# A change to a kernel

A Trainium2 kernel in raw Bass. Each change is traced through the code before it is run; then its result is given, and at the end why.

## The inputs

From the reference program:

~~~python
D_MODEL = 1024
BATCH = 1
SEQ = 4096
DEPTH = 1
HEAD_DIM = 64
SB_WIDTH = D_MODEL // 2
SB_HEADS = SB_WIDTH // HEAD_DIM
LRU_WIDTH = D_MODEL // 4
LRU_BLOCKS = LRU_WIDTH // HEAD_DIM
XA_WIDTH = D_MODEL // 4
XA_HEADS = XA_WIDTH // HEAD_DIM
D_MIX = SB_WIDTH + LRU_WIDTH + XA_WIDTH
N_MEM = 256
CONV_WIDTH = 4
LRU_C = 8.0
Q_BLOCK = 128
EPS = 1e-6
IN_SPLITS = (SB_WIDTH, SB_WIDTH, SB_WIDTH, SB_WIDTH, LRU_WIDTH, LRU_WIDTH, XA_WIDTH, XA_WIDTH)
D_IN = 4 * SB_WIDTH + 2 * LRU_WIDTH + 2 * XA_WIDTH
kernel_name = 'hymba_style_stickbreak_rglru_memxattn'
_drawn_inputs = setup_inputs
def setup_inputs(seed: int = 0) -> dict:
    key = jax.random.key(seed)
    ks = jax.random.split(key, 20)
    f32 = jnp.float32
    def gain(k, shape):
        return 1.0 + 0.02 * jax.random.normal(k, shape, f32)
    u = jax.random.uniform(ks[12], (DEPTH, LRU_WIDTH), f32, minval=0.9, maxval=0.999)
    a0 = u ** (1.0 / LRU_C)
    return {
        'x': jax.random.normal(ks[0], (BATCH, SEQ, D_MODEL), f32),
        'mem': jax.random.normal(ks[1], (BATCH, N_MEM, D_MODEL), f32),
        'norm_g': gain(ks[2], (DEPTH, D_MODEL)),
        'w_in': jax.random.normal(ks[3], (DEPTH, D_MODEL, D_IN), f32) * D_MODEL ** -0.5,
        'sb_q_g': gain(ks[4], (DEPTH, HEAD_DIM)),
        'sb_k_g': gain(ks[5], (DEPTH, HEAD_DIM)),
        'conv_w': jax.random.normal(ks[6], (DEPTH, CONV_WIDTH, LRU_WIDTH), f32) * CONV_WIDTH ** -0.5,
        'conv_b': 0.01 * jax.random.normal(ks[7], (DEPTH, LRU_WIDTH), f32),
        'w_rg': jax.random.normal(ks[8], (DEPTH, LRU_BLOCKS, HEAD_DIM, HEAD_DIM), f32) * HEAD_DIM ** -0.5,
        'b_rg': 0.01 * jax.random.normal(ks[9], (DEPTH, LRU_WIDTH), f32),
        'w_ig': jax.random.normal(ks[10], (DEPTH, LRU_BLOCKS, HEAD_DIM, HEAD_DIM), f32) * HEAD_DIM ** -0.5,
        'b_ig': 0.01 * jax.random.normal(ks[11], (DEPTH, LRU_WIDTH), f32),
        'lru_lambda': jnp.log(a0) - jnp.log1p(-a0),
        'xa_q_g': gain(ks[13], (DEPTH, HEAD_DIM)),
        'xa_k_g': gain(ks[14], (DEPTH, HEAD_DIM)),
        'mem_g': gain(ks[15], (DEPTH, D_MODEL)),
        'w_mem_kv': jax.random.normal(ks[16], (DEPTH, D_MODEL, 2 * XA_WIDTH), f32) * D_MODEL ** -0.5,
        'w_out': jax.random.normal(ks[17], (DEPTH, D_MIX, D_MODEL), f32) * D_MIX ** -0.5,
    }
def setup_inputs(seed=0):
    import zlib
    import numpy as np
    out = dict(_drawn_inputs(seed))
    spreads = {}
    factors = {'norm_g': 5.681,
     'sb_q_g': 8.0,
     'sb_k_g': 8.0,
     'conv_b': 12.635,
     'b_rg': 64.0,
     'b_ig': 64.0,
     'xa_q_g': 8.0,
     'xa_k_g': 8.0,
     'mem_g': 8.0}
    for name, (base, spread) in spreads.items():
        noise = np.random.default_rng([zlib.crc32(name.encode()), seed]).standard_normal(out[name].shape)
        drawn = base * np.exp(spread * noise) if base else spread * noise
        out[name] = __import__('jax').numpy.asarray(drawn.astype(out[name].dtype))
    for name, factor in factors.items():
        out[name] = (out[name] * factor).astype(out[name].dtype)
    return out
~~~

## The kernel

This version passes the check below. Parts that the changes do not touch are left out, as marked.

~~~python
from contextlib import ExitStack
import numpy as np
import concourse.bass as bass
from concourse import mybir
F32 = mybir.dt.float32
F16 = mybir.dt.float16
BF16 = mybir.dt.bfloat16
I32 = mybir.dt.int32
U32 = mybir.dt.uint32
ALU = mybir.AluOpType
ACT = mybir.ActivationFunctionType
AX = mybir.AxisListType
RMAX = bass.bass_isa.ReduceOp.max
P = 128
# ... lines 15 to 21 left out
def hybrid_layer(nc, x, mem, norm_g, w_in, sb_q_g, sb_k_g, conv_w, conv_b, w_rg, b_rg, w_ig, b_ig,
                 lru_lambda, xa_q_g, xa_k_g, mem_g, w_mem_kv, w_out, out):
    S, D = x.shape[1], x.shape[2]
    NT = S // P
    KD = D // P
    GC = 512
    HD = sb_q_g.shape[1]
    HS = D // 2 // HD
    HX = D // 4 // HD
    NM = mem.shape[1]
    MT = NM // P
    LW = conv_w.shape[2]
# ... lines 34 to 40 stand in the diff
    ORDER = [G_Q, G_K, G_XA, G_LRU, G_SG, G_V]
    OC = D // GC
# ... lines 43 to 49 left out
    k_kept = nc.dram_tensor("k_kept", (NT, P, HS // 2, P), F32, kind="Internal").ap()
    v_kept = nc.dram_tensor("v_kept", (NT, P, 2, GC), F16, kind="Internal").ap()
    gate_kept = nc.dram_tensor("gate_kept", (NT, P, GC), F32, kind="Internal").ap()
    carry_kept = nc.dram_tensor("carry_kept", (NT, P, HS), F32, kind="Internal").ap()
    ctx = ExitStack()
    with ctx:
        def sb(name, shape, dt=F32):
            return ctx.enter_context(nc.sbuf_tensor(name, shape, dt))
        def sem(name):
# ... lines 59 to 68 stand in the diff
        x_res = sb("x_res", [P, D])
        y_hi = sb("y_hi", [P, KD, P], F16)
        y_lo = sb("y_lo", [P, KD, P], F16)
        q_raw = sb("q_raw", [P, HS, HD])
        k_raw = sb("k_raw", [P, HS, HD])
# ... lines 74 to 80 stand in the diff
        turned = sb("turned", [P, 2, 2 * HB, P], F16)
        turned_f32 = turned[:, :, :, :].rearrange("p a c t -> p (a c t)").bitcast(F32).rearrange("p (c t) -> p c t", t=P)
        squares = turned[:, 0, :, :].rearrange("p c t -> p (c t)").bitcast(F32)
        mk_t = sb("mk_t", [P, HX // 2, NM])
# ... lines 85 to 93 left out
        ident = sb("ident", [P, P])
        restart = sb("restart", [P, HB * SEG], BF16)
# ... lines 96 to 99 left out
        gk = sb("gk", [P, 1])
# ... lines 101 to 119 left out
        ss_m = sb("ss_m", [P, MT * HX])
        rs_m = sb("rs_m", [P, MT * HX])
# ... lines 122 to 127 stand in the diff
        go_on = sb("go_on", [P, 1], I32)
        mx = sb("mx", [P, HX])
        neg_mx = sb("neg_mx", [P, HX])
# ... lines 131 to 147 left out
        bank = [ctx.enter_context(nc.psum_tensor(f"bank{i}", [P, GC], F32)) for i in range(8)]
        PROJ = bank[0:2]
        SCORE = bank[2:4]
# ... lines 151 to 158 stand in the diff
            mixed den_done rden_done gx_done y_mixed y_steps y_scaled turned_y y_hi_done y_lo_done
            x_sq x_rs_mid x_rs x_scaled turned_x x_hi_done x_lo_done out0_read out_ready left_done
            halo""".split()
# ... lines 162 to 164 left out
        x_loaded = sem("x_loaded")
# ... lines 166 to 171 stand in the diff
        kv_loaded = sem("kv_loaded")
# ... lines 173 to 186 left out
        fail_ones = sem("fail_ones")
# ... lines 188 to 201 left out
        def have(eng, signal, tile, each=1, short=0, ahead_of_loop=False):
            if not isinstance(tile, int) or tile >= 0:
                eng.wait_ge(signal, each * (tile + 1) - short)
                if ahead_of_loop or (not isinstance(tile, int) and eng.engine.name in alone):
                    eng.sem_inc(passed, 1)
        def have_dma(eng, signal, tile):
            have(eng, signal, tile, 16)
# ... lines 209 to 212 left out
        def steps(eng, body):
            for n in (-1, 0, 1):
                body(n, n % 2)
            with eng.Fori(1, NT // 2 - 1) as pair:
                body(2 * pair, 0)
# ... lines 218 to 224 stand in the diff
        far_kv = sem("far_kv")
        far_loaded = sem("far_loaded")
        far_stored = sem("far_stored")
# ... lines 228 to 240 stand in the diff
        consts = [0]
        block = ctx.enter_context(nc.Block())
        @block.sync
        def _(sp):
            def load_chunk(c):
                st = STAGE[c]
                before = [b for b in range(c) if STAGE[b] == st]
                if before:
                    sp.wait_ge(w_lo, before[-1] + 1)
                src = w_in_g[ORDER[c]] if c < 6 else w_out_g[c - 6]
                sp.dma_start(stage[st], src).then_inc(stage_loaded[st], 16)
            sp.dma_start(xy[:, :], x_t[0]).then_inc(x_loaded, 16)
# ... lines 253 to 257 left out
            sp.dma_start(mem_raw, mem_v).then_inc(mem_loaded, 16)
            sp.dma_start(mem_gain, mem_g[0:1, :].to_broadcast([P, D])).then_inc(mem_loaded, 16)
            sp.dma_start(kv_raw, w_kv_v).then_inc(kv_loaded, 16)
# ... lines 261 to 269 left out
            for dst, src in loads:
                sp.dma_start(dst, src, allow_slow_non_contiguous=True).then_inc(const_loaded, 16)
            sp.wait_ge(zeroed, 1)
            for dst, src in ((rg_blocks, w_rg), (ig_blocks, w_ig)):
# ... lines 274 to 279 stand in the diff
                for signal in ready:
                    have(sp, signal, tile)
                sp.dma_start(dst[tile], src).then_inc(kept[name], 16)
            def body(n, p):
                X, A, B, C = stages(n)
                q = 1 - p
                if C:
                    sp.dma_start(x_res[:, :], x_t[n - 2]).then_inc(res_loaded, 16)
                if B:
# ... lines 289 to 297 stand in the diff
                    sp.dma_start(xy[:, :], x_t[n + 1]).then_inc(x_loaded, 16)
                if isinstance(n, int) and n == 0:
                    for c in range(3, CH):
                        load_chunk(c)
                if A:
                    have_dma(sp, kept["gate"], n - 1)
# ... lines 304 to 309 stand in the diff
                    have_dma(sp, stored, n - 2)
            steps(sp, body)
            def row(i, w, before, n_steps):
                for dst, src in ((q_t[:, :, :], q_kept[i]), (gate[:, 0, 0:GC], gate_kept[i]),
# ... lines 314 to 321 stand in the diff
                sp.dma_start(out_t[i], x_res[:, :]).then_inc(far_stored, 16)
                have(sp, far_stored, w, 16)
            rest(sp, row)
        @block.gpsimd
        def _(pool):
            pool.memset(ident[:, :], 0.0).then_inc(ident_zero, 1)
# ... lines 328 to 340 stand in the diff
                pool.wait_ge(w_top, c + 1)
# ... lines 342 to 356 left out
            def body(n, p):
                X, A, B, C = stages(n)
                first = isinstance(n, int) and n == 0
                if first:
# ... lines 361 to 363 left out
                        chunk_max(c)
# ... lines 365 to 378 stand in the diff
                    pool.tensor_scalar(rs[:, :], ss[:, :], 1.0 / HD, EPS, ALU.mult, ALU.add).then_inc(s["rs_mid"], 1)
                    have(pool, s["rs_mid"], n)
                    pool.tensor_tensor(rs[:, :], rs[:, :], mhalf_c[:, :].to_broadcast([P, 20]), ALU.pow
# ... lines 382 to 392 left out
                if X:
# ... lines 394 to 397 left out
                    have(pool, s["x_rs_mid"], n + 1)
# ... lines 399 to 404 stand in the diff
            pool.partition_all_reduce(left_all[:, :], left_max[:, :], P, RMAX).then_inc(left_top_all, 1)
        @block.scalar
        def _(act):
# ... lines 408 to 413 left out
            def lru_exp():
                act.wait_ge(lam_abs, 1)
                act.activation(tiny[:, 1, :], tiny[:, 0, :], ACT.Exp, scale=-1.0).then_inc(lam_exp, 1)
            def memory_values(m):
                at = slice(m * HX * HD, (m + 1) * HX * HD)
# ... lines 419 to 421 left out
                act.activation(mk_squares[:, at], SCORE[m][:, 0:HX * HD], ACT.Square).then_inc(m_kv_sq, 1)
            def chunk_high(c):
                act.wait_ge(w_factor, c + 1)
                if c < 6:
# ... lines 426 to 428 left out
                    for k in range(KD):
                        last = act.activation(w_pair[:, g, 0, k, :], stage[STAGE[c]][:, k, :], ACT.Copy,
                                              scale=g_scaled[:, c % 2, k:k + 1])
# ... lines 432 to 435 left out
            def turned_high(signal):
                for b in range(2):
                    last = act.activation(turned[:, 0, 4 * b:4 * b + 4, :], TURN[b][:, :].rearrange("p (c t) -> p c t", t=P),
                                          ACT.Copy, scale=WTOP)
                last.then_inc(signal, 1)
            def body(n, p):
                X, A, B, C = stages(n)
# ... lines 443 to 447 left out
                    chunk_high(1)
# ... lines 449 to 456 stand in the diff
                    act.activation(q_raw[:, :, :], PROJ[0][:, :].rearrange("p (h d) -> p h d", d=HD), ACT.Copy,
                                   scale=unscale[:, G_Q:G_Q + 1])
                    act.activation(squares, PROJ[0][:, :], ACT.Square, scale=unscale[:, G_Q:G_Q + 1]
# ... lines 460 to 477 stand in the diff
                    act.activation(k_raw[:, :, :], PROJ[1][:, :].rearrange("p (h d) -> p h d", d=HD), ACT.Copy,
                                   scale=unscale[:, G_K:G_K + 1])
                    act.activation(squares, PROJ[1][:, :], ACT.Square, scale=unscale[:, G_K:G_K + 1]
                                   ).then_inc(s["k_read"], 1)
                if first:
                    chunk_high(3)
                    for m in range(MT):
# ... lines 485 to 492 stand in the diff
                    have(act, s["y_mixed"], n - 2)
                    u = unscale[:, G_XA:G_XA + 1]
                    act.activation(xq_raw[:, :, :], PROJ[0][:, 0:HX * HD].rearrange("p (h d) -> p h d", d=HD), ACT.Copy,
                                   scale=u)
# ... lines 497 to 501 left out
                if B:
                    have(act, s["gates_done"], n - 1)
                    have(act, s["h_done"], n - 2)
                    for g, (dst, bias) in enumerate(((rec_g, brg), (in_g, big))):
                        for h in range(LH):
                            at = (g * LH + h) * P
# ... lines 508 to 515 left out
                if B:
# ... lines 517 to 519 left out
                    for h in range(LH):
                        act.activation(tanh_l[:, h, :], rec_g[:, h, :], ACT.Tanh, scale=rate[:, h:h + 1])
# ... lines 522 to 528 stand in the diff
                                              bias=neg_mx[:, h:h + 1], scale=ZSCALE, accum_out=den[:, h:h + 1])
                    last.then_inc(s["p_done"], 1)
# ... lines 531 to 535 left out
                if A:
                    have(act, proj_done[3], n)
                    u = unscale[:, G_LRU:G_LRU + 1]
                    act.activation(lx_raw[:, :], PROJ[1][:, 0:LW], ACT.Copy, scale=u)
                    act.activation(gate[:, p, D // 2:D // 2 + LW], PROJ[1][:, LW:GC], ACT.Sigmoid, scale=u
# ... lines 541 to 554 stand in the diff
                    have(act, proj_done[4], n)
# ... lines 556 to 566 stand in the diff
                    have(act, s["turned_p"], n - 1)
                    act.activation(turned_f32[:, 0:4, :], TURN[0][:, :].rearrange("p (c t) -> p c t", t=P), ACT.Copy
# ... lines 569 to 578 left out
            def row(i, w, before, n_steps):
                with act.Fori(0, n_steps) as j:
                    u = before + j
                    have(act, far["scored"], u)
                    for odd in range(2):
                        z = SCORE[odd][:, :].rearrange("p (h s) -> p h s", s=P)
                        act.activation(fail[:, odd::2, 0:P], z, ACT.Sigmoid, scale=-ZSCALE)
                        last = act.activation(take[:, odd::2, 0:P], z, ACT.Sigmoid, scale=ZSCALE)
                    last.then_inc(far["sigmoids"], 1)
                    have(act, far["turned"], u)
                    turned_high(far["t_act"])
                    have(act, far["summed"], u)
                have(act, far_row["turned_y"], w)
                act.activation(y_hi[:, 0:4, :], TURN[0][:, :].rearrange("p (c t) -> p c t", t=P), ACT.Copy
                               ).then_inc(far_row["hi"], 1)
            rest(act, row)
        @block.vector
        def _(dve):
# ... lines 597 to 678 left out
            def memory_keys():
                for m in range(MT):
                    dve.wait_ge(m_kv_sq, m + 1)
                    at = slice(m * HX * HD, (m + 1) * HX * HD)
                    dve.tensor_reduce(ss_m[:, m * HX:(m + 1) * HX], mk_squares[:, at].rearrange("p (h d) -> p h d", d=HD),
                                      AX.X, ALU.add).then_inc(m_kv_sum, 1)
            def memory_keys_norm():
                dve.wait_ge(m_rs, 2)
                heads = mk_raw.rearrange("p (h d) -> p h d", d=HD)
# ... lines 688 to 696 left out
            def turned_low(signal):
                for b in range(2):
                    last = dve.scalar_tensor_tensor(turned[:, 1, 4 * b:4 * b + 4, :],
                                                    TURN[b][:, :].rearrange("p (c t) -> p c t", t=P), WTOP,
                                                    turned[:, 0, 4 * b:4 * b + 4, :], ALU.mult, ALU.subtract)
                last.then_inc(signal, 1)
            def body(n, p):
                X, A, B, C = stages(n)
# ... lines 705 to 714 left out
                if B:
                    have(dve, s["turned_qk"], n - 1)
                    have_dma(dve, kept["q"], n - 2)
                    dve.tensor_scalar(q_t[:, :, :], TURN[0][:, :].rearrange("p (c t) -> p c t", t=P), gq[:, :], None,
                                      ALU.mult).then_inc(s["q_evac"], 1)
# ... lines 720 to 723 left out
                    dve.tensor_copy(conv_in[:, :, TAPS - 1:], SMALL[:, 2 * P:4 * P].rearrange("p (h t) -> p h t", t=P)
                                    ).then_inc(s["xqc_evac"], 1)
# ... lines 726 to 737 left out
                def head_sums(signal, done, at, heads):
                    have(dve, signal, n)
# ... lines 740 to 757 stand in the diff
                                             ALU.mult, ALU.mult).then_inc(done, 1)
                if A:
                    head_sums(s["q_read"], s["q_sum"], 0, HS)
                if first:
# ... lines 762 to 769 stand in the diff
                    next_chunk(3)
                    memory_keys()
                    lru_start()
# ... lines 773 to 783 stand in the diff
                    head_sums(s["xa_read"], s["xq_sum"], 2 * HS, HX)
                    silu(s["xa_read"], s["gate_x"], PROJ[0][:, HX * HD:GC], slice(D - HX * HD, D), G_XA)
# ... lines 786 to 788 left out
                if B:
# ... lines 790 to 795 left out
                    dve.tensor_scalar(neg_mx[:, :], mx[:, :], -ZSCALE, None, ALU.mult).then_inc(s["neg_done"], 1)
# ... lines 797 to 810 left out
                if B:
# ... lines 812 to 816 left out
                    flat = "p h t -> p (h t)"
                    dve.scalar_tensor_tensor(beta[:, :, :].rearrange(flat), tanh_l[:, :, :].rearrange(flat), -2.0,
                                             beta[:, :, :].rearrange(flat), ALU.mult, ALU.mult).then_inc(s["beta_steps"], 1)
# ... lines 820 to 823 left out
                if first:
                    chunk_factor(6)
                    chunk_low(6)
# ... lines 827 to 834 stand in the diff
                    have(dve, s["u_done"], n - 1)
                    for h in range(LH):
# ... lines 837 to 844 stand in the diff
                    if isinstance(n, int) and n < 0:
                        chunk_top(0)
                if B:
# ... lines 848 to 904 left out
            dve.wait_ge(s["left_done"], NT)
# ... lines 906 to 922 stand in the diff
                    dve.tensor_copy(carry[:, 0, :], fail[:, :, 0])
                    dve.tensor_tensor(take[:, :, 0:P], take[:, :, 0:P], fail[:, :, 1:P + 1], ALU.mult
                                      ).then_inc(far["weights"], 1)
# ... lines 926 to 928 left out
                    dve.tensor_tensor(xy[:, 0:GC], xy[:, 0:GC], HEADS[:, :], ALU.add).then_inc(far["added"], 1)
# ... lines 930 to 933 left out
                dve.tensor_reduce(y_max[:, :], xy[:, 0:GC], AX.X, ALU.max, apply_absolute_value=True).then_inc(far_row["steps"], 1)
# ... lines 935 to 943 left out
                dve.tensor_scalar(xy[:, 0:GC], xy[:, 0:GC], y_inv[:, :], TOP, ALU.mult, ALU.mult).then_inc(far_row["scaled"], 1)
                have(dve, far_row["hi"], w)
                dve.tensor_tensor(y_lo[:, 0:4, :], TURN[0][:, :].rearrange("p (k t) -> p k t", t=P), y_hi[:, 0:4, :],
                                  ALU.subtract).then_inc(far_row["lo"], 1)
                have(dve, far_row["products"], w)
                for c in range(OC):
# ... lines 950 to 955 stand in the diff
            pe.wait_ge(const_made, 1)
# ... lines 957 to 985 left out
            def body(n, p):
                X, A, B, C = stages(n)
# ... lines 988 to 1002 left out
                if B:
# ... lines 1004 to 1014 left out
                    for c in range(LH):
# ... lines 1016 to 1043 stand in the diff
                    for h in range(HX):
                        r = slice((h % 2) * HD, (h % 2 + 1) * HD)
                        last = pe.matmul(SCORE[h % 2][:, (h // 2) * NM:(h // 2 + 1) * NM], xq_t[r, h // 2, :],
# ... lines 1047 to 1049 left out
                    for g, blocks in enumerate((rg_blocks, ig_blocks)):
                        for h in range(LH):
                            at = (g * LH + h) * P
# ... lines 1053 to 1066 left out
                def turn_weights(src, signal):
                    for i in range(8):
# ... lines 1069 to 1104 stand in the diff
                    have(pe, s["y_hi_done"], n - 2)
                    have(pe, s["y_lo_done"], n - 2)
# ... lines 1107 to 1133 left out
            def row(i, w, before, n_steps):
                have(pe, far_loaded, w, 64, ahead_of_loop=True)
                with pe.Fori(0, n_steps) as j:
                    u = before + j
                    have(pe, far_kv, u, 32)
# ... lines 1139 to 1145 stand in the diff
                        last = pe.transpose(TURN[h // 4][:, (h % 4) * P:(h % 4 + 1) * P], take[:, h, 0:P], ident[:, :])
                    last.then_inc(far["turned"], 1)
                    have(pe, far["t_act"], u)
                    have(pe, far["t_dve"], u)
                    for h in range(HS):
                        cols = slice(h * HD, (h + 1) * HD)
                        pe.matmul(HEADS[:, cols], turned[:, 0, h, :], v_sb[:, 0, 0, cols], start=True, stop=False)
                        pe.matmul(HEADS[:, cols], turned[:, 0, h, :], v_sb[:, 0, 1, cols], start=False, stop=False)
                        last = pe.matmul(HEADS[:, cols], turned[:, 1, h, :], v_sb[:, 0, 0, cols], start=False, stop=True)
                    last.then_inc(far["summed"], 1)
                    have(pe, far["added"], u)
                have(pe, far_row["scaled"], w)
                for k in range(4):
                    last = pe.transpose(TURN[0][:, k * P:(k + 1) * P], xy[:, k * P:(k + 1) * P], ident[:, :])
                last.then_inc(far_row["turned_y"], 1)
                have(pe, far_row["lo"], w)
                for c in range(OC):
                    for k in range(4):
                        pe.matmul(PROJ[c][:, :], y_hi[:, k, :], wo_pair[:, c, 0, k, :], start=k == 0, stop=False)
                        pe.matmul(PROJ[c][:, :], y_hi[:, k, :], wo_pair[:, c, 1, k, :], start=False, stop=False)
                        last = pe.matmul(PROJ[c][:, :], y_lo[:, k, :], wo_pair[:, c, 0, k, :], start=False, stop=k == 3)
                last.then_inc(far_row["products"], 1)
                have(pe, far_row["result"], w)
# ... lines 1169 to 1185 left out
~~~

## The check

Each version is built for the chip and then run in the instruction-level simulator with its race detector on. The run must end, and the outputs must be finite and agree with the reference within bounds. A version can fail by a data race, a semaphore race, a deadlock, NaN or inf, wrong values, a read of memory that it has not written, or a refusal by the build. The simulator fills memory that was never written with NaN and refuses most reads of bytes that still belong to an earlier tile. The race detector takes semaphore waits and drains, with what follows from them, as order. Queue order serves between TensorE's matmuls and transposes, except in the row-tile case below; on another engine it does not order a compute instruction's write after an earlier compute instruction's read, whatever the distance. It also counts as data races, when nothing orders them, two engines on one PSUM bank and 32-partition quadrant, reads included; two matmuls from different row tiles of one tiling mode into one bank and quadrant; and two Pool instructions in which different Q7 cores both read or both write the same 16 partitions, the cores being counted from each operand's start partition. A wait on an engine's compute instruction covers its earlier compute instructions. Most reads of SBUF or PSUM bytes last written under another tensor's name are refused, padding included.

## Change 1, to the kernel above

~~~diff
--- before.py
+++ after.py
@@ -34,7 +34,8 @@
     LH = LW // P
     TAPS = conv_w.shape[1]
     ZSCALE = HD ** -0.5
-    HW = 2 * P
+    HALF = P // 2
+    HW = P
     SEG = HW + 1
     HB = HS // 2
     G_Q, G_K, G_V, G_SG, G_LRU, G_XA = range(6)
@@ -59,10 +60,13 @@
             return ctx.enter_context(nc.semaphore(name))
         w_pair = sb("w_pair", [P, 6, 2, KD, GC], F16)
         wo_pair = sb("wo_pair", [P, OC, 2, KD, GC], F16)
-        fail_g = sb("fail_and_take", [P, HS * SEG + HS * HW])
+        fail_g = sb("fail_and_take", [P, HS * SEG + HS * HW + HX * NM + 2 * GC])
         fail = fail_g[:, 0:HS * SEG].rearrange("p (h s) -> p h s", s=SEG)
         take = fail_g[:, HS * SEG:HS * SEG + HS * HW].rearrange("p (h s) -> p h s", s=HW)
-        probs = fail[:, 0:HX, 0:NM]
+        at = HS * SEG + HS * HW
+        probs = fail_g[:, at:at + HX * NM].rearrange("p (h m) -> p h m", m=NM)
+        at += HX * NM
+        v_back = fail_g[:, at:at + 2 * GC].bitcast(F16).rearrange("p (b a n) -> p b a n", b=2, a=2)
         xy = sb("xy", [P, D])
         x_hi = sb("x_hi", [P, KD, P], F16)
         x_lo = sb("x_lo", [P, KD, P], F16)
@@ -74,7 +78,7 @@
         xq_raw = sb("xq_raw", [P, HX, HD])
         lx_raw = sb("lx_raw", [P, LW])
         v_sb = sb("v_sb", [P, 2, 2, GC], F16)
-        k_t = sb("k_t", [P, 2, HS // 2, P])
+        k_t = sb("k_t", [P, 2, HS // 2, HALF + P])
         q_t = sb("q_t", [P, HS // 2, P])
         xq_t = sb("xq_t", [P, HX // 2, P])
         gate = sb("gate", [P, 2, D])
@@ -122,6 +126,9 @@
         ss_x = sb("ss_x", [P, 1])
         rs_x = sb("rs_x", [P, 1])
         carry = sb("carry", [P, 2, HS])
+        seen = sb("seen", [P, HALF])
+        done_keys = sb("done_keys", [P, 1])
+        new_keys = sb("new_keys", [P, 1])
         left = sb("left", [P, HS])
         left_max = sb("left_max", [P, 1])
         left_all = sb("left_all", [P, 1])
@@ -151,8 +158,7 @@
         TURN = bank[4:6]
         SMALL = bank[6]
         HEADS = bank[7]
-        names = """turned_qk q_evac k_evac xqc_evac scores0 scores1 sig0 sig1 masked0 masked1 scan0 scan1
-            w0 w1 turned_w0 turned_w1 w0_act w0_dve w1_act w1_dve heads0 heads1
+        names = """turned_qk q_evac k_evac xqc_evac scores sig masked scan w turned_w w_act w_dve heads
             q_read k_read xa_read lru_read sg_read v_hi v_read q_sum k_sum xq_sum rs_mid rs_done normed
             gate_x gate_l gate_sb xa_scores mx_done neg_done p_done turned_p p_act p_dve
             conv gates_done gates_read tanh_done beta_steps ui_done beta_done u_done h_done
@@ -166,6 +172,11 @@
         res_loaded = sem("res_loaded")
         stored = sem("stored")
         kept = {k: sem(k + "_kept") for k in ("q", "k", "v", "gate", "carry")}
+        seen_made = sem("seen_made")
+        seen_copied = sem("seen_copied")
+        restart_copied = sem("restart_copied")
+        v_back_old = sem("v_back_old")
+        v_back_new = sem("v_back_new")
         const_loaded = sem("const_loaded")
         gain_loaded = sem("gain_loaded")
         mem_loaded = sem("mem_loaded")
@@ -218,7 +229,7 @@
                 body(2 * pair + 1, 1)
             for n in range(NT - 2, NT + 2):
                 body(n, n % 2)
-        step_names = "scored sigmoids ends scanned weights turned t_act t_dve summed added".split()
+        step_names = "scored sigmoids cut ends scanned weights turned t_act t_dve summed added fresh".split()
         far = {n: sem("far_" + n) for n in step_names}
         row_names = "zero gated steps scaled turned_y hi lo products result".split()
         far_row = {n: sem("far_row_" + n) for n in row_names}
@@ -228,13 +239,15 @@
         left_top = sem("left_top")
         left_top_all = sem("left_top_all")
         go_on_set = sem("go_on_set")
+        keys_set = sem("keys_set")
         def rest(eng, row):
             eng.wait_ge(go_on_set, 1)
             flag = eng.value_load(go_on[0:1, 0:1])
             with eng.If(flag > 0):
                 with eng.Fori(0, NT // 2 - 1) as r:
-                    row(r + 2, 2 * r, (NT - 1) * r, r + 1)
-                    row(NT - 1 - r, 2 * r + 1, (NT - 1) * r + r + 1, NT - 2 - r)
+                    row(r + 1, 2 * r, NT * r, r + 1)
+                    row(NT - 1 - r, 2 * r + 1, NT * r + r + 1, NT - 1 - r)
+                row(NT // 2, NT - 2, NT * (NT // 2 - 1), NT // 2)
             eng.end_ifs()
         CH = 6 + OC
         STAGE = [0, 1, 2, 0, 1, 2, 1, 2]
@@ -274,6 +287,9 @@
                 for b in range(LW // HD):
                     r = (b % 2) * HD
                     sp.dma_start(dst[r:r + HD, b // 2, r:r + HD], src[0, b]).then_inc(const_loaded, 16)
+            sp.wait_ge(seen_made, 1)
+            sp.dma_start(seen[HALF:P, :], seen[0:HALF, :]).then_inc(seen_copied, 16)
+            sp.dma_start(restart[HALF:P, :], restart[0:HALF, :]).then_inc(restart_copied, 16)
             n_const = 16 * (len(loads) + 2 * (LW // HD))
             consts[0] = n_const
             def keep(name, dst, src, tile, ready):
@@ -289,9 +305,9 @@
                     have_dma(sp, kept["q"], n - 2)
                     have_dma(sp, kept["k"], n - 2)
                     keep("q", q_kept, q_t[:, :, :], n - 1, [s["q_evac"]])
-                    keep("k", k_kept, k_t[:, q, :, :], n - 1, [s["k_evac"]])
+                    keep("k", k_kept, k_t[:, q, :, HALF:], n - 1, [s["k_evac"]])
                     have_dma(sp, kept["carry"], n - 2)
-                    keep("carry", carry_kept, carry[:, q, :], n - 1, [s["w1"]])
+                    keep("carry", carry_kept, carry[:, q, :], n - 1, [s["w"]])
                 if X and not (isinstance(n, int) and n < 0):
                     have(sp, s["turned_y"], n - 2)
                     have(sp, s["turned_x"], n)
@@ -304,6 +320,13 @@
                     have_dma(sp, kept["v"], n - 1)
                     keep("gate", gate_kept, gate[:, p, 0:GC], n, [s["gate_sb"]])
                     keep("v", v_kept, v_sb[:, p, :, :], n, [s["v_read"]])
+                    if isinstance(n, int) and n == 0:
+                        sp.wait_ge(fail_ones, 1)
+                    have(sp, s["heads"], n - 1)
+                    have_dma(sp, v_back_old, n - 1)
+                    have_dma(sp, v_back_new, n - 1)
+                    sp.dma_start(v_back[HALF:P, p, :, :], v_sb[0:HALF, p, :, :]).then_inc(v_back_old, 16)
+                    sp.dma_start(v_back[0:HALF, q, :, :], v_sb[HALF:P, p, :, :]).then_inc(v_back_new, 16)
                 if C:
                     have(sp, s["out_ready"], n - 2)
                     sp.dma_start(out_t[n - 2], x_res[:, :]).then_inc(stored, 16)
@@ -314,8 +337,8 @@
                                  (carry[:, 0, :], carry_kept[i]), (x_res[:, :], out_t[i])):
                     sp.dma_start(dst, src).then_inc(far_loaded, 16)
                 with sp.Fori(0, n_steps) as j:
-                    key = nc.s_assert_within(i - 2 - j, 0, NT - 3)
-                    sp.dma_start(k_t[:, 0, :, :], k_kept[key]).then_inc(far_kv, 16)
+                    key = nc.s_assert_within(i - 1 - j, 0, NT - 2)
+                    sp.dma_start(k_t[:, 0, :, HALF:], k_kept[key]).then_inc(far_kv, 16)
                     sp.dma_start(v_sb[:, 0, :, :], v_kept[key]).then_inc(far_kv, 16)
                     have(sp, far["summed"], before + j)
                 have(sp, far_row["result"], w)
@@ -328,13 +351,18 @@
             pool.memset(rg_blocks[:, :, :], 0.0)
             pool.memset(ig_blocks[:, :, :], 0.0).then_inc(zeroed, 1)
             pool.memset(mhalf_c[:, :], -0.5)
+            pool.memset(seen[:, :], 1.0)
             pool.memset(restart[:, :], 0.0)
-            pool.memset(k_t[:, 1, :, :], 0.0)
-            pool.memset(v_sb[:, 1, :, :], 0.0)
+            pool.memset(k_t[:, 0, :, 0:HALF], 0.0)
             pool.memset(h_sb[:, :, :], 0.0)
             pool.memset(conv_in[:, :, :], 0.0).then_inc(zeroed, 1)
             pool.wait_ge(zeroed, 2)
-            pool.memset(restart[:, :].rearrange("p (h s) -> p h s", s=SEG)[:, :, HW:SEG], 1.0)
+            by_head = restart[:, :].rearrange("p (h s) -> p h s", s=SEG)
+            pool.memset(by_head[:, :, HW:SEG], 1.0)
+            pool.affine_select(out=by_head[:, :, HALF:HW], in_=by_head[:, :, HALF:HW], compare_op=ALU.is_gt, fill=1.0,
+                               base=0, pattern=[[0, HB], [-1, HALF]], channel_multiplier=1)
+            pool.affine_select(out=seen[:, :], in_=seen[:, :], compare_op=ALU.is_gt, fill=0.0, base=0,
+                               pattern=[[-1, HALF]], channel_multiplier=1).then_inc(seen_made, 1)
             pool.affine_select(out=ident[:, :], in_=ident[:, :], compare_op=ALU.not_equal, fill=1.0, base=0,
                                pattern=[[-1, P]], channel_multiplier=1).then_inc(const_made, 1)
             def chunk_max(c):
@@ -365,14 +393,12 @@
                     memory_heads()
                     chunk_max(5)
                 if B:
-                    for half in range(2):
-                        have(pool, s[f"sig{half}"], n - 1)
-                        hs = slice(half * HB, half * HB + HB)
-                        pool.affine_select(out=fail[:, hs, P:HW], in_=fail[:, hs, P:HW], compare_op=ALU.is_gt, fill=1.0,
-                                           base=0, pattern=[[0, HB], [-1, P]], channel_multiplier=1)
-                        pool.affine_select(out=take[:, hs, P:HW], in_=take[:, hs, P:HW], compare_op=ALU.is_gt, fill=0.0,
-                                           base=0, pattern=[[0, HB], [-1, P]], channel_multiplier=1
-                                           ).then_inc(s[f"masked{half}"], 1)
+                    if isinstance(n, int) and n == 1:
+                        pool.wait_ge(seen_copied, 16)
+                    have(pool, s["sig"], n - 1)
+                    pool.tensor_tensor(take[:, :, HALF:], take[:, :, HALF:],
+                                       seen[:, :].unsqueeze(1).to_broadcast([P, HS, HALF]), ALU.mult
+                                       ).then_inc(s["masked"], 1)
                 if A:
                     have(pool, s["xq_sum"], n)
                     have(pool, s["normed"], n - 1)
@@ -399,6 +425,7 @@
                     pool.tensor_tensor(rs_x[:, :], rs_x[:, :], mhalf_c[:, :], ALU.pow).then_inc(s["x_rs"], 1)
                 if first:
                     pool.wait_ge(w_lo, CH)
+                    pool.memset(v_back[0:HALF, 0, :, :], 0.0)
                     pool.memset(fail[:, :, HW:SEG], 1.0).then_inc(fail_ones, 1)
             steps(pool, body)
             pool.wait_ge(left_top, 1)
@@ -449,8 +476,9 @@
                 if B:
                     have(act, s["turned_qk"], n - 1)
                     have_dma(act, kept["k"], n - 2)
-                    act.activation(k_t[:, q, :, :], TURN[1][:, :].rearrange("p (c t) -> p c t", t=P), ACT.Copy,
-                                   scale=gk[:, :]).then_inc(s["k_evac"], 1)
+                    keys = TURN[1][:, :].rearrange("p (c t) -> p c t", t=P)
+                    act.activation(k_t[:, p, :, 0:HALF], keys[:, :, HALF:P], ACT.Copy, scale=gk[:, :])
+                    act.activation(k_t[:, q, :, HALF:], keys, ACT.Copy, scale=gk[:, :]).then_inc(s["k_evac"], 1)
                 if A:
                     have(act, proj_done[0], n)
                     have(act, s["x_sq"], n)
@@ -460,18 +488,15 @@
                                    ).then_inc(s["q_read"], 1)
                 if first:
                     chunk_high(2)
-                def sigmoids(half):
-                    have(act, s[f"scores{half}"], n - 1)
-                    for odd in range(2):
-                        hs = slice(half * HB + odd, half * HB + HB, 2)
-                        z = SCORE[odd][:, :].rearrange("p (h s) -> p h s", s=HW)
-                        act.activation(fail[:, hs, 0:HW], z, ACT.Sigmoid, scale=-ZSCALE)
-                        last = act.activation(take[:, hs, :], z, ACT.Sigmoid, scale=ZSCALE)
-                    last.then_inc(s[f"sig{half}"], 1)
                 if B:
                     if isinstance(n, int) and n == 1:
                         act.wait_ge(fail_ones, 1)
-                    sigmoids(0)
+                    have(act, s["scores"], n - 1)
+                    for odd in range(2):
+                        z = SCORE[odd][:, :].rearrange("p (h s) -> p h s", s=HW)
+                        act.activation(fail[:, odd::2, 0:HW], z, ACT.Sigmoid, scale=-ZSCALE)
+                        last = act.activation(take[:, odd::2, :], z, ACT.Sigmoid, scale=ZSCALE)
+                    last.then_inc(s["sig"], 1)
                 if A:
                     have(act, proj_done[1], n)
                     have(act, s["q_sum"], n)
@@ -485,8 +510,6 @@
                         memory_values(m)
                     lru_exp()
                     chunk_high(4)
-                if B:
-                    sigmoids(1)
                 if A:
                     have(act, proj_done[2], n)
                     have(act, s["k_sum"], n)
@@ -522,7 +545,6 @@
                         last = act.activation(decay[:, h, :], rec_g[:, h, :], ACT.Exp, scale=rate[:, h:h + 1])
                     last.then_inc(s["tanh_done"], 1)
                     have(act, s["neg_done"], n - 1)
-                    have(act, s["w0"], n - 1)
                     have(act, s["rden_done"], n - 2)
                     for h in range(HX):
                         last = act.activation(probs[:, h, :], SCORE[h % 2][:, (h // 2) * NM:(h // 2 + 1) * NM], ACT.Exp,
@@ -541,14 +563,12 @@
                                    ).then_inc(s["lru_read"], 1)
                 if first:
                     chunk_high(6)
-                def weights_high(turned_done, evac_done):
-                    have(act, turned_done, n - 1)
+                if B:
+                    have(act, s["turned_w"], n - 1)
                     have(act, s["xq_sum"], n if A else n - 1)
                     if X:
                         have(act, s["x_sq"], n + 1)
-                    turned_high(evac_done)
-                if B:
-                    weights_high(s["turned_w0"], s["w0_act"])
+                    turned_high(s["w_act"])
                     have(act, s["beta_steps"], n - 1, 3)
                     act.activation(beta[:, :, :], beta[:, :, :], ACT.Sqrt).then_inc(s["beta_done"], 1)
                 if A:
@@ -556,11 +576,12 @@
                     have_dma(act, kept["gate"], n - 1)
                     act.activation(gate[:, p, 0:GC], PROJ[0][:, :], ACT.Sigmoid, scale=unscale[:, G_SG:G_SG + 1]
                                    ).then_inc(s["sg_read"], 1)
-                if B:
-                    weights_high(s["turned_w1"], s["w1_act"])
                 if A:
                     have(act, proj_done[5], n)
-                    have(act, s["heads1"], n - 1)
+                    have(act, s["heads"], n - 1)
+                    if not isinstance(n, int) or n:
+                        have_dma(act, v_back_old, n - 2)
+                        have_dma(act, v_back_new, n - 2)
                     have_dma(act, kept["v"], n - 1)
                     act.activation(v_sb[:, p, 0, :], PROJ[1][:, :], ACT.Copy, scale=VDOWN).then_inc(s["v_hi"], 1)
                 if B:
@@ -740,18 +761,19 @@
                     dve.tensor_reduce(ss[:, at:at + heads],
                                       squares[:, 0:heads * HD].rearrange("p (h d) -> p h d", d=HD), AX.X, ALU.add
                                       ).then_inc(done, 1)
-                def stick(half):
-                    have(dve, s[f"masked{half}"], n - 1)
-                    flat = fail_g[:, half * HB * SEG:(half + 1) * HB * SEG][:, ::-1]
-                    dve.tensor_tensor_scan(flat, flat, restart[:, ::-1], 1.0, ALU.mult, ALU.max
-                                           ).then_inc(s[f"scan{half}"], 1)
-                    have(dve, s[f"scan{half}"], n - 1)
-                    hs = slice(half * HB, half * HB + HB)
-                    if half == 0:
-                        have_dma(dve, kept["carry"], n - 2)
-                    dve.tensor_copy(carry[:, q, hs], fail[:, hs, 0])
-                    dve.tensor_tensor(take[:, hs, :], take[:, hs, :], fail[:, hs, 1:SEG], ALU.mult
-                                      ).then_inc(s[f"w{half}"], 1)
+                def stick():
+                    if isinstance(n, int) and n == 1:
+                        dve.wait_ge(restart_copied, 16)
+                    have(dve, s["masked"], n - 1)
+                    for half in range(2):
+                        flat = fail_g[:, half * HB * SEG:(half + 1) * HB * SEG][:, ::-1]
+                        last = dve.tensor_tensor_scan(flat, flat, restart[:, ::-1], 1.0, ALU.mult, ALU.max)
+                    last.then_inc(s["scan"], 1)
+                    have(dve, s["scan"], n - 1)
+                    have_dma(dve, kept["carry"], n - 2)
+                    dve.tensor_copy(carry[:, q, :], fail[:, :, 0])
+                    dve.tensor_tensor(take[:, :, :], take[:, :, :], fail[:, :, 1:SEG], ALU.mult
+                                      ).then_inc(s["w"], 1)
                 def silu(signal, done, src, cols, group):
                     have(dve, signal, n)
                     dve.scalar_tensor_tensor(gate[:, p, cols], src, unscale[:, group:group + 1], gate[:, p, cols],
@@ -762,8 +784,6 @@
                     next_chunk(2)
                     for m in range(MT):
                         memory_turned(m)
-                if B:
-                    stick(0)
                 if A:
                     head_sums(s["k_read"], s["k_sum"], HS, HS)
                 if first:
@@ -773,11 +793,11 @@
                     next_chunk(4)
                     chunk_factor(5)
                 if B:
-                    stick(1)
+                    stick()
                     if isinstance(n, int) and n == 1:
                         dve.memset(left[:, :], 0.0).then_inc(s["left_done"], 1)
                     else:
-                        have(dve, s["w1"], n - 1)
+                        have(dve, s["w"], n - 1)
                         have(dve, s["left_done"], n - 2)
                         dve.tensor_tensor(left[:, :], left[:, :], carry[:, q, :], ALU.max).then_inc(s["left_done"], 1)
                 if A:
@@ -827,8 +847,8 @@
                     chunk_top(7)
                     memory_keys_turned()
                 if B:
-                    have(dve, s["w0_act"], n - 1)
-                    turned_low(s["w0_dve"])
+                    have(dve, s["w_act"], n - 1)
+                    turned_low(s["w_dve"])
                 if A:
                     silu(s["sg_read"], s["gate_sb"], PROJ[0][:, :], slice(0, GC), G_SG)
                 if B:
@@ -837,8 +857,6 @@
                         last = dve.tensor_tensor_scan(h_sb[:, h, :], decay[:, h, :], in_g[:, h, :],
                                                       h_sb[:, h, P - 1:P], ALU.mult, ALU.add)
                     last.then_inc(s["h_done"], 1)
-                    have(dve, s["w1_act"], n - 1)
-                    turned_low(s["w1_dve"])
                 if X:
                     have(dve, s["x_rs"], n + 1)
                     dve.tensor_scalar(xy[:, :], xy[:, :], rs_x[:, :], None, ALU.mult).then_inc(s["x_scaled"], 1)
@@ -906,17 +924,28 @@
             dve.tensor_reduce(left_max[:, :], left[:, :], AX.X, ALU.max).then_inc(left_top, 1)
             dve.wait_ge(left_top_all, 1)
             dve.tensor_scalar(go_on[:, :], left_all[:, :], 0.0, None, ALU.is_gt).then_inc(go_on_set, 1)
+            zeros = x_hi[:, 0, :]
             def row(i, w, before, n_steps):
                 have(dve, far_loaded, w, 64)
+                dve.memset(done_keys[0:HALF, :], 1.0)
+                dve.memset(new_keys[0:HALF, :], 0.0)
                 dve.memset(xy[:, 0:GC], 0.0).then_inc(far_row["zero"], 1)
                 have(dve, far_row["zero"], w, ahead_of_loop=True)
                 with dve.Fori(0, n_steps) as j:
                     u = before + j
                     have(dve, far["sigmoids"], u)
+                    near = fail[:, :, HALF:P]
+                    dve.tensor_scalar(near, near, done_keys[:, :], None, ALU.max)
+                    near = take[:, :, HALF:P]
+                    dve.tensor_scalar(near, near, new_keys[:, :], None, ALU.mult).then_inc(far["cut"], 1)
+                    have(dve, far["cut"], u)
+                    dve.memset(done_keys[0:HALF, :], 0.0)
+                    dve.memset(new_keys[0:HALF, :], 1.0).then_inc(far["fresh"], 1)
+                    have(dve, far["fresh"], u)
                     dve.tensor_copy(fail[:, :, P], carry[:, 0, :]).then_inc(far["ends"], 1)
                     for h in range(HS):
                         flat = fail[:, h, 0:P][:, ::-1]
-                        last = dve.tensor_tensor_scan(flat, flat, restart[:, 0:P], carry[:, 0, h:h + 1], ALU.mult, ALU.max)
+                        last = dve.tensor_tensor_scan(flat, flat, zeros, carry[:, 0, h:h + 1], ALU.mult, ALU.max)
                     last.then_inc(far["scanned"], 1)
                     have(dve, far["ends"], u)
                     have(dve, far["scanned"], u)
@@ -950,6 +979,10 @@
                     part = x_res[:, c * GC:(c + 1) * GC]
                     last = dve.scalar_tensor_tensor(part, PROJ[c][:, :], y_un[:, 0, c:c + 1], part, ALU.mult, ALU.add)
                 last.then_inc(far_row["result"], 1)
+            dve.memset(zeros, 0.0)
+            dve.memset(done_keys[:, :], 0.0)
+            dve.memset(new_keys[:, :], 1.0).then_inc(keys_set, 1)
+            dve.wait_ge(keys_set, 1)
             rest(dve, row)
         @block.tensor
         def _(pe):
@@ -1016,28 +1049,24 @@
                         pe_last = pe.transpose(SMALL[:, (2 + c) * P:(3 + c) * P], lx_raw[:, c * P:(c + 1) * P], ident[:, :])
                     pe_last.then_inc(s["turned_qk"], 1)
                 project(0, [(s["gate_sb"], n - 1)])
-                def scores(half):
-                    for h in range(half * HB, half * HB + HB):
-                        r = slice((h % 2) * HD, (h % 2 + 1) * HD)
-                        at = ((h // 2) % 2) * HW
-                        z = SCORE[h % 2]
-                        pe.matmul(z[:, at:at + P], q_t[r, h // 2, :], k_t[r, p, h // 2, :], start=True, stop=True)
-                        last = pe.matmul(z[:, at + P:at + HW], q_t[r, h // 2, :], k_t[r, q, h // 2, :], start=True, stop=True)
-                    last.then_inc(s[f"scores{half}"], 1)
                 if B:
                     have(pe, s["q_evac"], n - 1)
                     have(pe, s["k_evac"], n - 1)
-                    have(pe, s["p_done"], n - 2)
-                    scores(0)
+                    have(pe, s["p_done"], n - 2, ahead_of_loop=True)
+                    for c in range(HS // 2):
+                        for top in (0, HALF):
+                            for odd in range(2):
+                                r = slice(odd * HD, (odd + 1) * HD)
+                                last = pe.matmul(SCORE[odd][top:top + HALF, c * HW:(c + 1) * HW],
+                                                 q_t[r, c, top:top + HALF], k_t[r, q, c, top:top + HW],
+                                                 start=True, stop=True)
+                    last.then_inc(s["scores"], 1)
                 project(1, [(s["v_read"], n - 1)])
-                if B:
-                    have(pe, s["sig0"], n - 1)
-                    scores(1)
                 if static and n == 0:
                     memory_product()
                 project(2, [(s["q_read"], n)])
                 if B:
-                    have(pe, s["sig1"], n - 1)
+                    have(pe, s["sig"], n - 1)
                     have(pe, s["xqc_evac"], n - 1)
                     if static and n == 1:
                         pe.wait_ge(m_done, 1)
@@ -1069,36 +1098,31 @@
                         last = pe.transpose(TURN[i // 4][:, (i % 4) * P:(i % 4 + 1) * P],
                                             src[:, i // 2, (i % 2) * P:(i % 2 + 1) * P], ident[:, :])
                     last.then_inc(signal, 1)
-                def weigh(half_heads, signal):
-                    for i in range(4):
-                        cols = slice((half_heads * 4 + i) * HD, (half_heads * 4 + i + 1) * HD)
-                        for own in range(2):
-                            hi, lo = turned[:, 0, 2 * i + own, :], turned[:, 1, 2 * i + own, :]
-                            v = v_sb[:, q if own else p, :, cols]
-                            pe.matmul(HEADS[:, cols], hi, v[:, 0, :], start=own == 0, stop=False)
-                            pe.matmul(HEADS[:, cols], hi, v[:, 1, :], start=False, stop=False)
-                            last = pe.matmul(HEADS[:, cols], lo, v[:, 0, :], start=False, stop=own == 1)
-                    last.then_inc(signal, 1)
-                if B:
-                    have(pe, s["w0"], n - 1)
+                if B:
+                    have(pe, s["w"], n - 1)
                     if C:
                         have(pe, s["y_lo_done"], n - 2)
-                    turn_weights(take[:, 0:4, :], s["turned_w0"])
+                    for h in range(HS):
+                        last = pe.transpose(TURN[h // 4][:, (h % 4) * P:(h % 4 + 1) * P], take[:, h, :], ident[:, :])
+                    last.then_inc(s["turned_w"], 1)
                 project(4, [(s["gate_x"], n)])
                 if static and n == 0:
                     memory_keys_turn()
                 if B:
-                    have(pe, s["w0_act"], n - 1)
-                    have(pe, s["w0_dve"], n - 1)
+                    have(pe, s["w_act"], n - 1)
+                    have(pe, s["w_dve"], n - 1)
                     have(pe, s["v_read"], n - 1)
-                    weigh(0, s["heads0"])
-                    have(pe, s["w1"], n - 1)
-                    turn_weights(take[:, 4:8, :], s["turned_w1"])
+                    have_dma(pe, v_back_old, n - 1)
+                    have_dma(pe, v_back_new, n - 2)
+                    for h in range(HS):
+                        cols = slice(h * HD, (h + 1) * HD)
+                        for hi_lo, part in ((0, 0), (0, 1), (1, 0)):
+                            for top, v in ((0, v_back), (HALF, v_sb)):
+                                last = pe.matmul(HEADS[top:top + HALF, cols], turned[:, hi_lo, h, top:top + HALF],
+                                                 v[:, q, part, cols], start=hi_lo + part == 0, stop=hi_lo == 1)
+                    last.then_inc(s["heads"], 1)
                 project(5, [(s["gate_l"], n)])
                 if B:
-                    have(pe, s["w1_act"], n - 1)
-                    have(pe, s["w1_dve"], n - 1)
-                    weigh(1, s["heads1"])
                     have(pe, s["p_done"], n - 1)
                     turn_weights(probs, s["turned_p"])
                 if C:
@@ -1139,7 +1163,7 @@
                     for h in range(HS):
                         r = slice((h % 2) * HD, (h % 2 + 1) * HD)
                         last = pe.matmul(SCORE[h % 2][:, (h // 2) * P:(h // 2 + 1) * P], q_t[r, h // 2, :],
-                                         k_t[r, 0, h // 2, :], start=True, stop=True)
+                                         k_t[r, 0, h // 2, HALF:], start=True, stop=True)
                     last.then_inc(far["scored"], 1)
                     have(pe, far["weights"], u)
                     for h in range(HS):
~~~

### Trace

1. The hunks, in order.
- Constants: `HALF = 64`, `HW` 256 to 128, `SEG` 129.
- `fail_g` keeps its size; `probs` and `v_back` become separate regions of it. `k_t` becomes `[P, 2, 4, 192]`; `seen`, `done_keys` and `new_keys` are new.
- Semaphores: the half-named ones merge; `seen_made`, `seen_copied`, `restart_copied`, `v_back_old`, `v_back_new`, `cut`, `fresh`, `keys_set` are new.
- `rest`: new row and step counts.
- SP: copies of `seen` and `restart`, `k_t[..., HALF:]` stores, two `v_back` DMAs per tile, key index `i - 1 - j`.
- Pool: memsets, triangular selects, one multiply replacing four selects.
- ACT: two key evacuations, merged sigmoids, `w0` wait removed before `probs`, merged `turned_high`.
- DVE: `stick` merged, one `turned_low`, cuts in the far row, `zeros = x_hi[:, 0, :]`.
- PE: scores in 64-row column tiles, head sums over two row tiles, far keys at `HALF:`.

2. Space. Before, `fail_g` was 8*257 + 8*256 = 4104 floats. After, it is 8*129 + 8*128 + 4*256 + 1024 = 4104. `restart` shrinks from 4*257 to 4*129 BF16, saving 1024 bytes; `k_t` grows by 2*4*64*4 = 2048 bytes and `seen` by 256. Growth is about 1.3 KiB per partition. The total is in left-out lines, so it cannot be formed.

3. Attention window. Query row t below 64 uses `k_t[r, q, c, 0:128]`: the previous tile's upper 64 keys followed by own keys 0..63. Row t at or above 64 uses columns 64..191: own keys 0..127. For the lower rows, slot s is own key s-64, visible if s-64 < t. For the upper rows, s is own key s, visible if s < t, so column s-64 < t-64. `seen[p, i]` keeps 1 where p - i > 0, and SP copies partitions 0..63 to 64..127. Both match. `restart` is handled alike: for i at or above p it is 1. With restart 1 the scan does max(fail*state, 1), and both factors are at most 1, so it returns 1. Masked positions hold 1, and multiplication continues below them. Correct.

4. Does each scan segment reset? Reversed, each segment starts at column 128, where restart is 1 and `fail` is 1. State becomes 1. `by_head[:, :, HW:SEG]` is set by memset over all partitions. The select on `HALF:HW` touches columns 64..127 with `fill=1.0`; p>=64 always passes p-i>0, leaving 0 until the SP copy of `restart[0:64]` lands there. Pool memset then select are on different columns; the memset of 0.0 precedes `zeroed` 2. The inc to `zeroed` is on conv_in's memset; a wait covers Pool's earlier instructions. `seen`'s memset is also before it. Good. The select's inc `seen_made` covers the earlier `restart` writes.

5. Key evacuation. At B, n=1 gives p=1, q=0: ACT writes `k_t[:, 1, :, 0:64]` from tile 0's upper keys and `k_t[:, 0, :, 64:192]`. Tile 0's scores read `k_t[:, 0, :, 0:192]`, with 0:64 zeroed by Pool. At n=2, q=1: scores read slot 1, whose 0:64 came from tile 0 and 64: from tile 1. At n=2 ACT writes `k_t[:, 0, :, 0:64]`, last read by tile 0's scores. ACT's wait on `turned_qk` at n=2 follows PE's scores of n=1 in PE order, so the read is covered. The Pool zero's write against the n=1 score read: ACT waits `fail_ones` only later. PE waits `const_made`, which comes after the k_t memset and covers earlier Pool instructions. Closed.

6. Does the write of slot p's 0:64 collide with the kept-K store? The store reads `HALF:` only, which is disjoint, and `kept["k"]` for n-2 guards slot q at n: tile n-3 stored slot q, and tile n-2 the other. Waiting to n-2 covers both.

7. Score matmuls. `SCORE[odd][top:top+64, c*128:...]`: row tile from `r` (odd*64), column tile from `top`. Odd selects the bank, so two row tiles never share a bank. The four c fill 512 columns, one bank. Different column tiles use other quadrants. Sigmoid writes `fail[:, odd::2, 0:128]` with h = 2c+odd: consistent. SCORE's reuse by `xa_scores` waits `s["sig"]` n-1; `p_done` n-2 guards the next tile's scores.

8. Head sums. `HEADS[top:top+64, cols]` with `turned[:, hi_lo, h, top:top+64]`, K=128, so it is one full row tile with two column tiles. Start flags: `start` is hi_lo+part == 0 for both tops, each clearing its own quadrants' bits. Per head, a `start` at head h clears the bank bits on those quadrants; heads before are complete by then. Within head h the order is hi0(top0), hi0(top64), hi1..., lo. Groups in different quadrants are independent, as the Trainium skill's PSUM page says. Fine. V operand: for lower rows slot s in 0..63 is the previous tile's key 64+s, in `v_back[0:64]`, and slots 64..127 are own keys 0..63, in `v_back[64:128]`. Upper rows use `v_sb[:, q]`. Indices match.

9. `v_back` timing. At A, n=0, p=0, q=1: old DMA writes `v_back[64:, 0]` from `v_sb[0:64, 0]`; new writes `v_back[0:64, 1]` from `v_sb[64:, 0]`. Tile 0's slot 0 lower half is zeroed by Pool, `fail_ones` awaited. For tile 1, old writes `v_back[64:, 1]`, new writes `v_back[0:64, 0]`. The latter overwrites what tile 0's head sum reads; SP waits `heads` n-1 = 0 first. At A step n=1, B tile 0 heads at step 1: PE issues heads before `project(5)` of n=1, whose v_read precedes SP. No cycle. PE for tile n-1 waits `v_back_old` to 16n (tile n-1) and `v_back_new` n-2. For tile 0, n-2=-1 is skipped; Pool's zero write precedes through SP's `fail_ones` and v_back_old, and ACT's `fail_ones` with scores too. SP issues them after `keep("v")`'s wait on `v_read` n, so both V halves exist.

10. Does an in-flight DMA share a semaphore? SP waits `v_back_old` and `v_back_new` n-1 before issuing n, so one is in flight. Is the count reached uniquely? Yes. ACT overwrites `v_sb[:, p]` at n after waiting both at n-2 and `heads` n-1. DVE writes part 1 after `v_hi`, by the unseen lines. `have_dma(act, ..., n-2)` is skipped only at n=0; n=1 gives -1, also skipped. Closed.

11. `v_back` sits in stage memory? `fail_g` aliases early staging, as `pool.wait_ge(w_lo, CH)` before its memsets suggests; the left-out lines 131-147 hold the aliases. SP waits `fail_ones` before the v_back write. `probs` at n=1 follows ACT's `fail_ones` wait. `take` likewise. `mem_raw` and friends may alias there too, already covered the same way for `fail`; `memory_product` reading them runs at n=0 on PE, and whether the bytes of `v_back` are still read there rests on left-out lines. The total 4104 floats is unchanged, so the aliased views are the same.

12. `probs` lost the `w0` wait: formerly it overlapped `fail`; now separate. Previous `probs` readers, PE `turned_p` for n-2, precede PE's `xa_scores` and so `neg_done`; other reads via `rden_done` n-2. Closed. The `take` overwrite by sigmoids at n: last read by PE transposes at n-1, in PE order before `scores`. `fail` overwrite: last read by DVE `w` n-1, awaited by PE before the transposes. `left` reads `carry`, kept apart.

13. `turned` buffer: now one `turned_high` fills all eight heads; `squares` aliases `turned[:, 0]`. ACT waits `xq_sum` n and `x_sq` n+1, so squares' readers finished. Then `turned_f32` evacuation of probs overwrites after `turned_p` n-1, which PE issues after heads. TURN banks: the probs transposes come after `heads`, after `w_act`/`w_dve`. TURN use by `turned_w` after qk evacuation: PE waited `q_evac`,`k_evac`. The y transposes wait similar signals; `y_lo_done` is awaited under C.

14. Deadlock check of merged order. ACT at n: sig, k_read, xa_read, gates, probs, lru, then `turned_w`. PE `turned_w` needs `w`, after DVE `stick`, which needs Pool `masked`, placed before Pool's `xq_sum` wait. ACT `probs` needs `neg_done`, after DVE stick. PE `project(4)` follows transposes without waiting ACT. No loop appears.

15. Far rows. Steps: row i does i steps, keys i-1 .. 0; rows 1..31. Loop r=0..14: rows r+1 and 31-r; `before` 32r then 32r+r+1; total per pair 32. Last row 16, w=30, before 480. Matches. Step 0 cuts tile i-1's upper keys for lower rows: `done_keys` 1 makes `fail` 1 and `new_keys` 0 zeroes `take`, columns 64..127. Correct. `far["cut"]` then `fresh` order the resets. In the next row, the memsets of `done_keys` and `new_keys` follow an earlier row's reads, covered by the waits on `cut`; `far_row["zero"]` is awaited before use. `zeros` overwrites `x_hi[:, 0]`; PE's last reads precede `left_done`... the projection for tile 31 precedes tile 31's carry. Dtype F16 data1 in the scan mirrors BF16 `restart`. `keys_set` orders it.

16. Partition legality: `memset(done_keys[0:HALF])` starts at 0; fine. Carry for lower rows covers previous-half keys, consistent with step 0's cut.

17. Pool race on `seen`/`restart` partial-partition ops: `v_back[0:HALF]` memset starts at partition 0 and shares no bytes. PE `have(p_done, n-2, ahead_of_loop=True)` only adds an increment to `passed`, on which no printed line waits.

18. Weighing. The riskiest new access is the `v_back[0:64, q]` DMA over bytes that tile n-1's head sum reads, closed by `have(sp, s["heads"], n - 1)`. No failure followed from the printed lines; the remaining doubt is the aliases and `passed` in left-out lines. The forecast is that it passes.

Verdict before the run: it passes the check (chance of passing: 72 in 100).

### Result

The version passed the check. It also gave the right result on a Trainium2 chip.

## Why change 1 passed

A near version failed with a data race:

~~~text
RaceCondition: Serialization hazard (Pool instruction with Q7 core 0 reading SBUF partitions 64-79 then Pool instruction with Q7 core 4 reading SBUF partitions 64-79): the earlier instruction is Pool instruction #355 and engine Pool is only synchronized with Pool instructions through #351 when the current instruction issues; two Q7 cores both reading, or both writing, the same 16 SBUF partitions at the same time can corrupt data and hang the Pool engine (seen on trn2 hardware). Make the Pool engine wait for the earlier instruction's completion before it issues the current one.
Earlier instruction:
[cut]
~~~

From that version to this one (the hunks that bear on the fault; 4 others are left out):

~~~diff
--- before.py
+++ after.py
@@ -127,4 +127,5 @@
         rs_x = sb("rs_x", [P, 1])
         carry = sb("carry", [P, 2, HS])
+        seen = sb("seen", [P, HALF])
         done_keys = sb("done_keys", [P, 1])
         new_keys = sb("new_keys", [P, 1])
@@ -172,4 +173,7 @@
         stored = sem("stored")
         kept = {k: sem(k + "_kept") for k in ("q", "k", "v", "gate", "carry")}
+        seen_made = sem("seen_made")
+        seen_copied = sem("seen_copied")
+        restart_copied = sem("restart_copied")
         v_back_old = sem("v_back_old")
         v_back_new = sem("v_back_new")
@@ -284,4 +288,7 @@
                     r = (b % 2) * HD
                     sp.dma_start(dst[r:r + HD, b // 2, r:r + HD], src[0, b]).then_inc(const_loaded, 16)
+            sp.wait_ge(seen_made, 1)
+            sp.dma_start(seen[HALF:P, :], seen[0:HALF, :]).then_inc(seen_copied, 16)
+            sp.dma_start(restart[HALF:P, :], restart[0:HALF, :]).then_inc(restart_copied, 16)
             n_const = 16 * (len(loads) + 2 * (LW // HD))
             consts[0] = n_const
@@ -345,4 +352,5 @@
             pool.memset(ig_blocks[:, :, :], 0.0).then_inc(zeroed, 1)
             pool.memset(mhalf_c[:, :], -0.5)
+            pool.memset(seen[:, :], 1.0)
             pool.memset(restart[:, :], 0.0)
             pool.memset(k_t[:, 0, :, 0:HALF], 0.0)
@@ -350,5 +358,10 @@
             pool.memset(conv_in[:, :, :], 0.0).then_inc(zeroed, 1)
             pool.wait_ge(zeroed, 2)
-            pool.memset(restart[:, :].rearrange("p (h s) -> p h s", s=SEG)[:, :, HW:SEG], 1.0)
+            by_head = restart[:, :].rearrange("p (h s) -> p h s", s=SEG)
+            pool.memset(by_head[:, :, HW:SEG], 1.0)
+            pool.affine_select(out=by_head[:, :, HALF:HW], in_=by_head[:, :, HALF:HW], compare_op=ALU.is_gt, fill=1.0,
+                               base=0, pattern=[[0, HB], [-1, HALF]], channel_multiplier=1)
+            pool.affine_select(out=seen[:, :], in_=seen[:, :], compare_op=ALU.is_gt, fill=0.0, base=0,
+                               pattern=[[-1, HALF]], channel_multiplier=1).then_inc(seen_made, 1)
             pool.affine_select(out=ident[:, :], in_=ident[:, :], compare_op=ALU.not_equal, fill=1.0, base=0,
                                pattern=[[-1, P]], channel_multiplier=1).then_inc(const_made, 1)
@@ -381,11 +394,10 @@
                     chunk_max(5)
                 if B:
+                    if isinstance(n, int) and n == 1:
+                        pool.wait_ge(seen_copied, 16)
                     have(pool, s["sig"], n - 1)
-                    for fill, area in ((1.0, fail), (0.0, take)):
-                        for top in (0, HALF):
-                            own = area[top:top + HALF, :, HALF:HW]
-                            last = pool.affine_select(out=own, in_=own, compare_op=ALU.is_gt, fill=fill, base=0,
-                                                      pattern=[[0, HS], [-1, HALF]], channel_multiplier=1)
-                    last.then_inc(s["masked"], 1)
+                    pool.tensor_tensor(take[:, :, HALF:], take[:, :, HALF:],
+                                       seen[:, :].unsqueeze(1).to_broadcast([P, HS, HALF]), ALU.mult
+                                       ).then_inc(s["masked"], 1)
                 if A:
                     have(pool, s["xq_sum"], n)
@@ -751,4 +763,6 @@
                                       ).then_inc(done, 1)
                 def stick():
+                    if isinstance(n, int) and n == 1:
+                        dve.wait_ge(restart_copied, 16)
                     have(dve, s["masked"], n - 1)
                     for half in range(2):
~~~

The riskiest place is the causal mask, because lower and upper query rows need the same triangle at different partition offsets. The near version gave Pool selects on `area[top:top + HALF, :, HALF:HW]`, with `top` 0 and 64. By the check's statement, Q7 cores are counted from the operand's start partition, so a select starting at 64 has core 0 on partitions 64-79. A neighbouring 128-partition operand starting at 0 has core 4 there. The message says exactly this: core 0, then core 4, reading 64-79, with Pool synchronized only through #351 and the earlier instruction being #355. The pair is not named. Of the Pool operands printed, only the `top = HALF` selects put core 0 on 64-79; the later instruction is likely a full-height Pool operation in lines left out. The `rs` one is an unlikely partner, since it waits for `xq_sum`, which DVE signals after its own wait on `masked`.

This version replaces the selects by one full-height `pool.tensor_tensor(take[:, :, HALF:], ...)` starting at partition 0, so each core keeps its own 16 partitions. The offset triangle is built from partition 0 and moved by SP: `sp.dma_start(seen[HALF:P, :], seen[0:HALF, :])`, guarded by `seen_copied`. `fail` needs no mask: `restart` holds 1 at hidden positions and the scan's `ALU.max` yields 1. DVE waits `restart_copied`. Since `restart` is no longer zero, the far scan uses `zeros`.

The trace in hindsight. The forecast was right; steps 3 and 4 show the mask is correct, but no step counts Q7 cores. Step 17 notes that the `v_back` memset "starts at partition 0", but closes on "shares no bytes" without naming that rule.
False: step 1, "head sums over two row tiles": they are two column tiles, K=128, as step 8 says. Step 10, "skipped only at n=0": also at n=1, as it then adds. Step 14, "without waiting ACT": `project(4)` waits `gate_x`, whose `silu` waits ACT's `xa_read`, issued earlier, so no loop. Step 12's "last read by DVE `w` n-1" holds only with n-1 as the step; by tile it is tile n-2's `w`.
Steps 2, 11 and 17 (`passed`) rest on left-out lines; the pass, in simulator and on chip, settles those doubts for this run.

To carry over. When a change makes Pool work on half the partitions, count the Q7 cores from each operand's start partition and compare with neighbouring Pool operands. A full-height operand fed by a DMA-shifted mask avoids the overlap here.
